# A change to a kernel

A Trainium2 kernel in raw Bass. Each change is traced through the code before it is run; then its result is given, and at the end why.

## The inputs

From the reference program:

~~~python
D_MODEL = 1024
BATCH = 1
SEQ = 256
DEPTH = 2
N_MIXERS = 2
N_SSD_LAYERS = (DEPTH + N_MIXERS - 1) // N_MIXERS
N_MLA_LAYERS = DEPTH // N_MIXERS
N_SUBLAYERS = 3
D_FF = 2816
FFN_RES_WEIGHT = 0.5
NORM_EPS = 1e-6
SSD_EXPAND = 2
D_INNER = SSD_EXPAND * D_MODEL
SSD_HEAD_DIM = 64
SSD_HEADS = D_INNER // SSD_HEAD_DIM
SSD_GROUPS = 8
SSD_HEADS_PER_GROUP = SSD_HEADS // SSD_GROUPS
SSD_STATE = 128
SSD_CONV = 5
SSD_CHUNK = 128
SSD_CONV_CH = D_INNER + 2 * SSD_GROUPS * SSD_STATE
SSD_IN = D_INNER + SSD_CONV_CH + 2 * SSD_HEADS
SSD_NORM_GROUP = D_INNER // SSD_GROUPS
MLA_HEADS = 16
MLA_Q_LORA = 384
MLA_KV_LORA = 256
MLA_NOPE = 64
MLA_ROPE = 32
MLA_V = 64
MLA_QK = MLA_NOPE + MLA_ROPE
MLA_IN = MLA_Q_LORA + MLA_KV_LORA + MLA_ROPE
ROPE_THETA = 10000.0
ATTN_Q_BLOCK = 128
MAX_POS_OFFSET = 1024
MIX_WIDTH = D_MODEL
RWKV_WIDTH = MIX_WIDTH // 2
HEAD_SIZE = 64
RWKV_HEADS = RWKV_WIDTH // HEAD_SIZE
DECAY_LORA = 64
AAA_LORA = 64
MV_LORA = 32
GATE_LORA = 128
def setup_inputs(seed=0):
    out = dict(first_inputs(seed))
    for name, value in second_inputs(seed + 1).items():
        if name != "x":
            out[name + "_2"] = value
    return out
def setup_inputs(seed=0):
    import zlib
    import numpy as np
    out = dict(_drawn_inputs(seed))
    spreads = {}
    factors = {'ssd_conv_b': 4.225,
     'ssd_d': 7.223,
     'mla_q_norm_g': 8.0,
     'mla_kv_norm_g': 4.238,
     'mla_q_head_g': 8.0,
     'mla_k_head_g': 8.0,
     'ada_b_2': 5.023,
     'ln1_g_2': 8.0,
     'w_up_2': 64.0,
     'a0_2': 6.565,
     'a_up_2': 7.354,
     'vres_down_2': 8.0,
     'vres_mu_2': 8.0,
     'vres_v0_2': 34.729,
     'vres_up_2': 8.0,
     'k_k_2': 64.0,
     'k_a_2': 8.0,
     'r_k_2': 7.165,
     'lnx_g_2': 64.0,
     'lnx_b_2': 64.0,
     'pool_scale_2': 64.0,
     'ln2_g_2': 64.0,
     'lnf_g_2': 31.035,
     'w0_2': 8.0,
     'peer_q_2': 4.028,
     'peer_keys_2': 4.54,
     'peer_u_2': 4.454,
     'peer_v_2': 3.638}
    for name, (base, spread) in spreads.items():
        noise = np.random.default_rng([zlib.crc32(name.encode()), seed]).standard_normal(out[name].shape)
        drawn = base * np.exp(spread * noise) if base else spread * noise
        out[name] = jnp.asarray(drawn.astype(out[name].dtype))
    for name, factor in factors.items():
        out[name] = (out[name] * factor).astype(out[name].dtype)
    return out
~~~

## The kernel

This version passes the check below. Parts that the changes do not touch are left out, as marked.

~~~python
from contextlib import ExitStack
import numpy as np
import concourse.bass as bass
from concourse import mybir
F32 = mybir.dt.float32
F32R = mybir.dt.float32r
BF16 = mybir.dt.bfloat16
I32 = mybir.dt.int32
U32 = mybir.dt.uint32
ALU = mybir.AluOpType
ACT = mybir.ActivationFunctionType
AX = mybir.AxisListType
P = 128
D = 1024
T = 256
DT = D // P
# ... lines 17 to 23 left out
MH, NOPE, ROPE, QK, MV = 16, 64, 32, 96, 64
# ... lines 25 to 33 left out
NSUB = 10
RING = 4
# ... lines 36 to 38 left out
MOD_GROUPS = {0: (1, 2), 2: (3, 4), 3: (5, 6), 5: (7, 8, 9)}
MOD_RING = 4
# ... lines 41 to 68 left out
def ring_plan():
    count, last = [0] * (RING + MORE), [None] * (RING + MORE)
    slot, held, before, at, cycle = [], [], [], 0, range(RING)
# ... lines 72 to 102 left out
IN_PARTS = (0, 1, 2, 3, 5, 6, 7, 8, 9)
# ... lines 104 to 108 left out
def dve_step(what, l):
    return len(RW_DVE) * l + RW_DVE.index(what) + 1
# ... lines 111 to 122 left out
ARENA_FREE = {BASE["ffn", f] + RING - 1: 8 * s for f, s in ((1, 2), (3, 5))}
# ... lines 124 to 137 stand in the diff
        ("pool_scale", 8), ("vres_mu", 1), ("vres_v0", 4), ("freq", 1),
# ... lines 139 to 142 left out
NCOLS = _cols()
CONSTS = {}
def _consts():
    n = 0
    for name, k in [("ident", P), ("ones", P), ("iota", P), ("half", P), ("mask4", 4 * P), ("maskn", 2 * P),
# ... lines 148 to 150 left out
    return n
# ... lines 152 to 158 stand in the diff
    "ssd_exp", "ssd_m", "ssd_y", "ssd_yev", "ssd_ysq", "ssd_ysum", "ssd_rs", "ssd_inv", "ssd_bc", "ssd_yn", "ssd_yhi", "ssd_ylo",
# ... lines 160 to 168 left out
    "pe_oh", "pe_w", "pe_wev", "pe_gelu", "pe_gated",
# ... lines 170 to 176 stand in the diff
        sem = {n: ctx.enter_context(nc.semaphore(n)) for n in SIGNALS}
        slot_full = [ctx.enter_context(nc.semaphore(f"slot_full_{i}")) for i in range(RING + MORE)]
        mod_full = [ctx.enter_context(nc.semaphore(f"mod_full_{i}")) for i in range(MOD_RING)]
        def sb_twice(name, shape, parts):
            with nc.sbuf_tensor(name, shape, F32) as whole:
                pass
            return whole, [sb(f"{name}_{i}", p, dt) for i, (p, dt) in enumerate(parts)]
        ring, (ring_lo,) = sb_twice("ring", [P, RING, 1024], [([P, RING, 1024], F32R)])
        whi = sb("weights_hi", [P, WS, 1024], F32R)
        with nc.sbuf_tensor("arena", [P, 128, 256], F32) as AR:
            pass
        sb("arena_low", [P, 30, 256])
        more_lo = sb("more_lo", [P, MORE, 1024], F32R)
        sb("arena_high", [P, 128 - 30 - 4 * MORE, 256])
        x = sb("x", [P, DT, T])
        h, (h_lo,) = sb_twice("h", [P, DT, T], [([P, DT, T], F32R)])
        hh, (h_hi,) = sb_twice("hh", [P, DT, T], [([P, DT, T], F32R)])
        vfirst = sb("vfirst", [P, 4, T])
        cols = sb("cols", [P, NCOLS])
        kept = sb("kept", [P, KEPT])
# ... lines 197 to 203 stand in the diff
        small, (gat_hi, _) = sb_twice("small", [P, 5, T], [([P, 4, T], F32R), ([P, T], F32)])
        ijg, rs, rv = small[:, 0:3, :], small[:, 3, :], small[:, 4, :]
        PS = ctx.enter_context(nc.psum_tensor("psum", [P, 8, 512], F32))
# ... lines 207 to 210 left out
        def raw(n):
            s = SLOT[n]
            if s < RING:
                return ring[:, s, :]
            return AR[:, 30 + 4 * (s - RING):34 + 4 * (s - RING), :].rearrange("p a b -> p (a b)")
# ... lines 216 to 219 left out
        def col(name, k=0, n=1):
            return cols[:, COLS[name] + k:COLS[name] + k + n]
        def const(name):
            s, n = CONSTS[name]
            return consts_d[:, s:s + n]
        def flat(v):
            return v.rearrange("p a b -> p (a b)")
        def bc(v, n):
            return v.rearrange("p (a b) -> p a b", b=1).to_broadcast([v.shape[0], v.shape[1], n])
        def rep(v, n):
            return v[:, None, :].to_broadcast([v.shape[0], n, v.shape[1]])
        EV, n_ev = {}, 0
        for name, count in (("ssd_in", len(SSD_ORDER)), ("mla_in", 6), (("mix_in", 0), 18),
                            (("peer_q", 0), 16), (("mix_in", 1), 19), (("peer_q", 1), 16)):
# ... lines 234 to 246 stand in the diff
        NST = AR[:, 29, 0:128].rearrange("p (a b) -> p a b", a=TT)
        XTOK = words(30, 46).rearrange("p (a b) -> p a b", a=TT)
        YHI, YLO = (more_lo[:, 4 * i:4 * i + 4, :].rearrange("p a b -> p (a b)").rearrange("p (k t) -> p k t", k=16) for i in range(2))
        CBS = words(94, 118).rearrange("p (g c) -> p g c", g=SSD_GROUPS)
# ... lines 251 to 269 left out
        STAT = AR[:, 30, :]
# ... lines 271 to 313 left out
        SELI = words(109, 110)
        SMX = words(110, 111)
        WALL = words(0, 128).rearrange("p (t j) -> p t j", t=T)
        OHI, OHJ = (work[:, 1024 * i:1024 * (i + 1)].rearrange("p (b t n) -> p b t n", b=2, t=4) for i in range(2))
        block = ctx.enter_context(nc.Block())
        @block.sync
        def _(sp):
            def act_store(l, j):
                sp.wait_ge(sem["pe_gelu"], NK * l + j + 1)
                sp.dma_start(acts_d[j], (rs, rv)[j % 2]).then_inc(sem[f"act_stored_{j % 2}"], 16)
            def act_back(l, j):
                sp.wait_ge(sem[f"act_stored_{j % 2}"], 16 * (NK // 2 * l + j // 2 + 1))
                if j < 4:
                    sp.wait_ge(sem["pe_w"], T // 4 * (l + 1))
                else:
                    sp.wait_ge(sem["pe_gated"], NK * l + j - 3)
                sp.dma_start(sil[:, j % 4, :], acts_d[j]).then_inc(sem[f"act_back_{j % 4}"], 16)
            sp.dma_start(cols[:, :], cols_d).then_inc(sem["loads"], 16)
            sp.dma_start(x[:, :, :], x_d).then_inc(sem["loads"], 16)
            sp.dma_start(kept[:, :], consts_d[:, 0:KEPT]).then_inc(sem["loads"], 16)
            for n in range(NBLOCKS):
                if BEFORE[n] is not None:
                    sp.wait_ge(sem["block_used"], BEFORE[n] + 1)
                if n in ARENA_FREE:
                    sp.wait_ge(sem["x_upd"], ARENA_FREE[n])
# ... lines 339 to 342 left out
                sp.dma_start(raw(n), stream[n]).then_inc(slot_full[SLOT[n]], 16)
                if n in UV and 4 <= m < NK + 4:
                    act_store(l, m - 4)
            sp.wait_ge(sem["out_ready"], DT)
            sp.dma_start(out_d, h[:, :, :]).then_inc(sem["out_done"], 16)
            sp.wait_ge(sem["out_done"], 16)
        @block.tensor
        def _(pe):
# ... lines 351 to 382 stand in the diff
                    mm = pe.matmul(PS[:, 2, 0:T], ones, SQ[:, d, :], start=(d == 0), stop=(d == DT - 1))
# ... lines 384 to 393 left out
            def columns_in_parts(out, w, wl):
                for d in range(DT):
                    for p, (lhs, rhs) in enumerate(((w, h_hi), (w, h_lo), (wl, h_hi))):
                        mm = pe.matmul(out, lhs[:, d, :], rhs[:, d, :], start=(d == 0 and p == 0), stop=(d == DT - 1 and p == 2))
                mm.then_inc(sem["block_used"], 1)
            def front(s, outs):
# ... lines 400 to 405 left out
                for d in range(DT):
# ... lines 407 to 410 left out
                for d in range(DT):
                    rounded(*third, last[1], last[2], d)
                for k, ((w, _), out, _) in enumerate(blocks + [(third, *last[1:])]):
                    for d in range(DT):
                        if k == 0:
# ... lines 416 to 422 stand in the diff
                        mm = pe.matmul(acc[:, d, :], lhs[:, d, :], rhs, start=False, stop=False, skip_group_check=True)
                mm.then_inc(sem["block_used"], 1)
            def ffn(s, f):
                base = BASE["ffn", f]
                front(s, ((PS[:, 0, 0:T], True), (PS[:, 0, T:2 * T], False), (PS[:, 1, 0:T], True)))
                for k in range(1, FT):
                    if k >= 2:
                        pe.wait_ge(sem["ffn_a"], FT * f + k - 1)
# ... lines 431 to 437 stand in the diff
                    pe.wait_ge(sem["gate_lo"], GATES["ffn", f] + j + 1)
                    rows_in_parts(w, wl, gat_hi[:, j % 2, :], gat_lo[:, j % 4, :])
            def project(first, count, ev, width=P, rows=0):
                if ev + PRIME > 0:
                    pe.wait_ge(sem["proj_evac"], ev + PRIME)
                def one(k, i):
                    w = arrived(first + k, i)
                    pe.wait_ge(sem["proj_evac"], i * 8 + (ev + k - 1 + PRIME))
                    for d in range(DT):
                        mm = pe.matmul(PS[rows:rows + width, k % 2, 0:T], w[:, d, 0:width],
                                       h[:, d, :], start=(d == 0), stop=(d == DT - 1))
                    mm.then_inc(sem["block_used"], 1)
# ... lines 450 to 455 left out
            def out_project(first, rhs, ktiles=8):
                for d in range(DT):
                    for b in range(ktiles // 8):
# ... lines 459 to 462 left out
                        mm.then_inc(sem["block_used"], 1)
            def ssd():
# ... lines 465 to 473 left out
                for p in range(3, last):
                    w, wl = parts(b0 + p)
                    if p >= 4:
                        pe.wait_ge(sem["proj_evac"], ev + p - 3)
# ... lines 478 to 485 stand in the diff
                            mm = pe.transpose(PS[:, 4, tt * 64:(tt + 1) * 64], DT0[0:64, tt * P:(tt + 1) * P], ident[0:64, 0:64])
# ... lines 487 to 496 left out
                    if p in (31, 36, 42, 47):
                        turn_x((31, 36, 42, 47).index(p))
# ... lines 499 to 557 left out
                for k in range(8):
                    pe.wait_ge(sem["ssd_ylo"], k + 1)
                    for d, (w, wl) in enumerate(first):
# ... lines 561 to 563 left out
                        if k == 7:
                            mm.then_inc(sem["block_used"], 1)
                for b in range(2):
                    for d in range(3 - 3 * b, DT):
# ... lines 568 to 574 left out
                        mm.then_inc(sem["block_used"], 1)
            def mla():
# ... lines 577 to 583 left out
                mm.then_inc(sem["block_used"], 1)
# ... lines 585 to 663 left out
            def rwkv(l):
                first, L = BASE["mix_in", l], 2 + l
                front(6 + 2 * l, [(PS[:, bank, 0:T], True) for bank in (0, 1, 6)])
                for p in range(3, 16 + L):
                    w, wl = parts(first + p)
# ... lines 669 to 675 stand in the diff
                            for m in range(4):
# ... lines 677 to 854 left out
            def peer(l):
# ... lines 856 to 896 left out
                with pe.Fori(0, NK // 4) as i:
                    for k in range(4):
                        w, wl = parts(v0 + k, i)
                        pe.wait_ge(sem["gate_lo"], i * 4 + (GATES["uv", l] + k + 1))
# ... lines 901 to 910 stand in the diff
                for s, stage in ((3 * i, lambda: ffn(3 * i, 2 * i)), (3 * i + 1, ssd if i == 0 else mla),
# ... lines 912 to 918 left out
            norm_sum(NSUB)
        @block.scalar
        def _(act):
            chain = [0]
            def link(ins):
                chain[0] += 1
                ins.then_inc(sem["act_chain"], 1)
                act.wait_ge(sem["act_chain"], chain[0])
            def ready(n, i=0):
                act.wait_ge(sem["block_used"], i * STEP + (n + 1))
            def norm_squares(s):
# ... lines 930 to 934 left out
                act.activation(rs[:, :], PS[:, 2, 0:T], ACT.Sqrt, bias=eps[:, 0:1], scale=1.0 / D).then_inc(sem["norm_sqrt"], 1)
                act.activation(rv[:, :], PS[:, 2, 0:T], ACT.Identity, bias=eps[:, 0:1], scale=1.0 / D).then_inc(sem["norm_sqrt"], 1)
            def shift(s):
                for d in range(DT):
                    act.wait_ge(sem["norm_scaled"], 8 * s + d + 1)
                    to = h_hi if s in IN_PARTS else h
                    act.activation(to[:, d, :], h[:, d, :], ACT.Identity, bias=modc[:, s, d:d + 1], scale=1.0)\
                       .then_inc(sem["h_ready"], 1)
            def split_hi(n, i=0):
                act.wait_ge(slot_full[SLOT[n]], i * 16 + HELD[n] * 16)
# ... lines 945 to 950 stand in the diff
                for k in range(FT):
                    split_hi(base + 2 * k + 4)
# ... lines 953 to 958 stand in the diff
                gate_hi(0)
# ... lines 960 to 965 left out
            def ssd():
                b0, o0, last = BASE["ssd_in"], BASE["ssd_out"], len(SSD_ORDER)
                split_hi(b0 + 3)
                def conv_out(xi):
                    j = SSD_ORDER[SSD_X[xi]][1]
                    act.wait_ge(sem["conv_step"], 4 * xi + 4)
                    act.activation(XBC[:, j, :], CVA[:, xi % 4, :], ACT.Silu, bias=col("conv_b", j), scale=1.0)\
# ... lines 973 to 978 left out
                for p, (kind, k) in enumerate(SSD_ORDER):
                    ready(b0 + p)
                    bank = PS[:, p % 4, 0:T]
                    if kind == "dt":
                        act.activation(AUX, bank, ACT.Abs, bias=col("dt_bias"), scale=1.0)
                        act.activation(DTF, bank, ACT.Relu, bias=col("dt_bias"), scale=1.0).then_inc(sem["proj_evac"], 1)
                    elif kind == "z":
                        act.activation(Z[:, k, :], bank, ACT.Silu).then_inc(sem["proj_evac"], 1)
                    else:
# ... lines 988 to 990 left out
                        act.activation(CVA[:, xi % 4, :], bank, ACT.Copy, scale=col("conv_w", CONV * k + 2)).then_inc(sem["proj_evac"], 1)
# ... lines 992 to 1021 left out
                def main(hd):
# ... lines 1023 to 1027 left out
                    act.activation(e[:, T:2 * T], b, ACT.Exp, bias=NST[:, 1, 32 + hd:33 + hd], scale=1.0).then_inc(sem["ssd_main"], 1)
                def other(hd):
# ... lines 1030 to 1032 left out
                    act.activation(e[:, 640:768], f[:, P:T], ACT.Exp, bias=NST[:, 1, hd:hd + 1], scale=1.0).then_inc(sem["ssd_exp"], 1)
# ... lines 1034 to 1040 left out
                act.activation(rs, PS[:, 0, 0:T], ACT.Sqrt, bias=eps[:, 0:1], scale=1.0 / 256).then_inc(sem["ssd_rs"], 1)
                act.activation(rv, PS[:, 0, 0:T], ACT.Identity, bias=eps[:, 0:1], scale=1.0 / 256).then_inc(sem["ssd_rs"], 1)
# ... lines 1043 to 1049 left out
            def mla():
# ... lines 1051 to 1090 left out
                for n in range(MH + 1):
                    if n < MH:
# ... lines 1093 to 1095 left out
                        for q in range(TT):
                            e = act.activation(PROB[:, n % 2, q, :], PS[:, n % 2, q * T:(q + 1) * T], ACT.Exp,
                                               bias=STAT[:, 8 * n + 2 + q:8 * n + 3 + q], scale=QK ** -0.5,
                                               accum_out=STAT[:, 8 * n + 4 + q:8 * n + 5 + q])
# ... lines 1100 to 1106 left out
            def rwkv(l):
# ... lines 1108 to 1116 left out
                for p in range(16 + L):
# ... lines 1118 to 1131 left out
                    elif p == L + 3:
                        act.wait_ge(sem["rw_lora"], 3 * l + 1)
                        for m in range(4):
                            e = act.activation(LD[:, m, :], PS[:, 2 + m // 2, (m % 2) * T:(m % 2 + 1) * T], ACT.Sigmoid,
                                               bias=col("w0", 4 * l + m), scale=1.0)
                        e.then_inc(sem["rw_act"], 1)
                    elif p == L + 4:
                        act.wait_ge(sem["rw_lora"], 3 * l + 2)
                        for m in range(4):
                            e = act.activation(AA[:, m, :], PS[:, 4 + m // 2, (m % 2) * T:(m % 2 + 1) * T], ACT.Sigmoid,
                                               bias=col("a0", 4 * l + m), scale=1.0)
# ... lines 1143 to 1148 left out
                    elif p == L + 7:
                        if l == 1:
                            act.wait_ge(sem["rw_vres"], 1)
                            for m in range(4):
                                e = act.activation(VS[:, m, :], PS[:, 2 + m // 2, (m % 2) * T:(m % 2 + 1) * T], ACT.Sigmoid,
                                                   bias=col("vres_v0", m), scale=1.0)
# ... lines 1155 to 1224 left out
            def peer(l):
# ... lines 1226 to 1255 left out
                def gate_hi(k, i):
                    act.wait_ge(sem["pe_gated"], i * 4 + (NK * l + k + 1))
                    act.wait_ge(sem["block_used"], i * 4 + (v0 + k - 3))
# ... lines 1259 to 1265 left out
                gate_hi(3, NK // 4 - 1)
# ... lines 1267 to 1273 stand in the diff
                        split_hi(FIRST[s] + p)
                norm_squares(s)
                if s in IN_PARTS and s not in EARLY:
# ... lines 1277 to 1279 left out
                if s in (0, 2, 3, 5):
                    ffn((0, 2, 3, 5).index(s))
                elif s == 1:
                    ssd()
                elif s == 4:
                    mla()
                elif s % 2 == 0:
# ... lines 1287 to 1291 left out
        def _(dve):
            chain = [0]
            def link(ins):
                chain[0] += 1
                ins.then_inc(sem["dve_chain"], 1)
                dve.wait_ge(sem["dve_chain"], chain[0])
            def ready(n):
                dve.wait_ge(sem["block_used"], n + 1)
# ... lines 1300 to 1302 left out
            def refine(r, v, t, done=None):
# ... lines 1304 to 1306 left out
                if done is None:
# ... lines 1308 to 1364 stand in the diff
                dve.wait_ge(sem["norm_sqrt"], 2 * s + 1)
# ... lines 1366 to 1372 stand in the diff
                       .then_inc(sem["norm_scaled" if s < NSUB else "out_ready"], 1)
                if s in IN_PARTS:
                    if s and s not in EARLY:
# ... lines 1376 to 1383 stand in the diff
                        split_lo(FIRST[s + 1] + p)
                for d in range(DT):
                    ready(last(d | 1))
                    dve.scalar_tensor_tensor(x[:, d, :], acc[:, d, :], modc[:, s, 16 + d:17 + d], x[:, d, :], ALU.mult, ALU.add)\
                       .then_inc(sem["x_upd"], 1)
            def split_lo(n, i=0):
                dve.wait_ge(sem["block_hi"], i * 4 + (NTH[n] + 1))
                dve.tensor_tensor(low(n), raw(n), whi[:, NTH[n] % WS, :].bitcast(F32), ALU.subtract)\
                   .then_inc(sem["block_lo"], 1)
            def rest_of_h(s):
                for d in range(DT):
                    dve.wait_ge(sem["h_ready"], 8 * s + d + 1)
                    dve.scalar_tensor_tensor(h_lo[:, d, :], h[:, d, :], modc[:, s, d:d + 1], h_hi[:, d, :].bitcast(F32), ALU.add,
                                             ALU.subtract).then_inc(sem["h_lo"], 1)
            def ffn(f):
# ... lines 1399 to 1401 left out
                def products(block):
                    total = 24 * len(MOD_GROUPS[s])
                    for m in range(ahead[0], min(total, (block + 1) * total // (3 * FT - 8))):
                        mod_products(s, m)
# ... lines 1406 to 1413 stand in the diff
                    dve.wait_ge(sem["block_used"], base + 2 * k + 2)
# ... lines 1415 to 1430 left out
            def ssd():
                b0, o0, last = BASE["ssd_in"], BASE["ssd_out"], len(SSD_ORDER)
                def conv(p, xi, tile):
                    o, src = CVA[:, xi % 4, :], PS[:, p % 4, 0:T]
                    dve.wait_ge(sem["proj_evac"], EV["ssd_in"] + p + 1 + PRIME)
                    for k, j in enumerate((0, 1, 3, 4)):
# ... lines 1437 to 1439 left out
                        dve.scalar_tensor_tensor(o[:, to], src[:, at], col("conv_w", CONV * tile + j), o[:, to], ALU.mult, ALU.add)\
                           .then_inc(sem["conv_step"], 1)
                for p, (kind, k) in enumerate(SSD_ORDER):
# ... lines 1443 to 1450 stand in the diff
                    elif p == 8:
# ... lines 1452 to 1456 left out
                    elif p == 11:
# ... lines 1458 to 1463 left out
                    elif p == 15:
# ... lines 1465 to 1580 left out
            def rwkv(l):
# ... lines 1582 to 1584 left out
                for p in range(16 + L):
                    n = order[p]
                    if not 14 <= n < 18:
# ... lines 1588 to 1591 left out
                        mu = col("vres_mu")[0:32, :] if n == 18 else col("mu", 14 * l + n)
                        dve.wait_ge(sem["proj_evac"], EV["mix_in", l] + p + 1 + PRIME)
                        link(dve.tensor_tensor(dif, z[:, 0:T], z[:, 1:1 + T], ALU.subtract))
# ... lines 1595 to 1602 stand in the diff
                        for m in range(2 * (p - L - 4), 2 * (p - L - 4) + 2):
# ... lines 1604 to 1606 left out
                    elif p == L + 8:
                        dve.wait_ge(sem["rw_kksum"], l + 1)
                        dve.tensor_scalar(rv, PS[:, 4, 0:T], 1e-24, None, ALU.max).then_inc(sem["rw_dve"], 1)
                    elif p == L + 9:
                        dve.wait_ge(sem["rw_act"], act_step("f", l))
                        dve.tensor_tensor(flat(K_), flat(K_), flat(S1), ALU.mult).then_inc(sem["rw_dve"], 1)
                    elif p == L + 10:
# ... lines 1614 to 1715 left out
            def peer(l):
# ... lines 1717 to 1796 left out
                dve.tensor_tensor(sm, tf, tf[:, :, 0:1].to_broadcast([P, 16, 16]), ALU.subtract).then_inc(sem["pe_top"], 1)
# ... lines 1798 to 1820 left out
                def gated(k, i, first=False):
                    dve.wait_ge(sem[f"act_back_{k % 4}"], i * 16 + (16 * (NK // 4 * l + k // 4 + 1)))
                    if not first:
                        dve.wait_ge(sem["block_used"], i * 4 + (v0 + k - 3))
# ... lines 1825 to 1844 left out
            dve.wait_ge(sem["inits"], 4)
            dve.wait_ge(sem["loads"], 48)
# ... lines 1847 to 1863 left out
            normed(NSUB)
        @block.gpsimd
        def _(pool):
            chain = [0]
            def link(ins):
                chain[0] += 1
                ins.then_inc(sem["pool_chain"], 1)
                pool.wait_ge(sem["pool_chain"], chain[0])
            def mod_loads(f):
                if f == 0:
# ... lines 1874 to 1879 stand in the diff
                with pool.Fori(0, blocks // MOD_RING - 1) as i:
# ... lines 1881 to 1886 stand in the diff
            pool.wait_ge(sem["aux_loads"], 16)
            pool.tensor_copy(CMB, CMASK).then_inc(sem["inits"], 1)
            pool.wait_ge(sem["loads"], 48)
            pool.tensor_copy(IDB[:, :], ident).then_inc(sem["inits"], 1)
# ... lines 1891 to 1898 left out
            pool.dma_start(ANG[:, 0, :].bitcast(I32), pos_d[0:1, :].to_broadcast([QK, T])).then_inc(sem["mla_pos"], 16)
            pool.dma_start(WUQ, wuq_d).then_inc(sem["mla_w"], 16)
            pool.dma_start(WUKV, wukv_d).then_inc(sem["mla_w"], 16)
# ... lines 1902 to 1905 left out
            for l in range(2):
                L = 2 + l
                pool.wait_ge(sem["x_upd"], 8 * (6 + 2 * l))
                pool.dma_start(RC, consts_d[:, CONSTS["mask4"][0]:CONSTS["mask4"][0] + RCN]).then_inc(sem["rw_w"], 16)
                pool.dma_start(WUP, lora_d[l]).then_inc(sem["rw_w"], 16)
                pool.dma_start(GUP, gup_d[l]).then_inc(sem["rw_w"], 16)
                pool.dma_start(POOLW, pool_d[l]).then_inc(sem["rw_w"], 16)
                if l == 1:
                    pool.dma_start(VUP[0:32, :], vup_d).then_inc(sem["rw_w"], 16)
# ... lines 1915 to 1957 left out
                pool.dma_start(KEYS, keys_d[l]).then_inc(sem["pe_keys"], 16)
def _columns(v, n):
    return np.ascontiguousarray(v.reshape(n, P).T)
# ... lines 1961 to 1970 left out
def _constants():
# ... lines 1972 to 1982 left out
    before, upto = i[:, None] < i[None, :], i[:, None] <= i[None, :]
# ... lines 1984 to 1996 left out
    put("causal", np.concatenate([np.where(i[:, None] <= i[None, :], 0, NEG), np.where(i[:, None] >= i[None, :], 0, NEG)],
                                 axis=1).astype(np.float32))
    pos = np.arange(1, T + 1, dtype=np.float32)
    put("ssd", np.concatenate([i[:, None] % 64 == i[None, 0:64]] + [np.broadcast_to(i[None, 0:32] % 2 == k, (P, 32)) for k in range(2)],
                              axis=1).astype(np.float32))
    put("recip", np.broadcast_to(np.concatenate([1.0 / np.minimum(pos, w) for w in (2, 4, 8, 16)]).astype(np.float32), (P, 4 * T)))
    return c
def kernel(**inputs):
    import concourse.bacc as bacc
# ... lines 2006 to 2013 stand in the diff
        for s in range(2):
            b = BASE["ffn", 2 * i + s]
            stream[b:b + 2 * FT:2] = _blocks(a["ffn_w_gate"][i, s])
            stream[b + 1:b + 2 * FT:2] = _blocks(a["ffn_w_up"][i, s])
            stream[b + 2 * FT:b + 3 * FT] = a["ffn_w_down"][i, s].reshape(FT, P, 1024)
    put("mod0", mods[:24])
    w = a["ssd_w_in"][0]
    first = {"z": 0, "xbc": ZT, "dt": ZT + XBCT}
    put("ssd_in", _blocks(np.concatenate([w, w[:, DIN + 4096:]], axis=1))[[first[kind] + k for kind, k in SSD_ORDER]])
    put("ssd_out", _blocks(a["ssd_w_out"][0])[[2 * d + b for b in range(2) for d in range(DT)]])
    put("mla_in", _blocks(a["mla_w_in"][0]))
    put("mla_out", _blocks(a["mla_w_out"][0]))
    for l in range(2):
        w = a["w_in_2"][l]
        put(("mix_in", l), _blocks(w if l == 0 else np.concatenate([w, a["vres_down_2"][0]], axis=1))[mix_order(l)])
# ... lines 2029 to 2031 left out
        u = a["peer_u_2"][l].reshape(NK, NK, 8, P).transpose(1, 3, 2, 0).reshape(NK, P, 1024)
        v = a["peer_v_2"][l].reshape(NK, NK, D).transpose(1, 0, 2)
        stream[b:b + NK] = u
        stream[b + NK:b + 2 * NK] = v
    freq = np.zeros(QK, np.float32)
# ... lines 2037 to 2043 stand in the diff
        "conv_w": a["ssd_conv_w"][0].reshape(CONV, XBCT, P).transpose(2, 1, 0).reshape(P, XBCT * CONV),
        "conv_b": _columns(a["ssd_conv_b"], XBCT), "ssd_d": _columns(np.repeat(a["ssd_d"][0], 64), ZT),
        "ssd_g": _columns(a["ssd_norm_g"], ZT), "q_norm": _columns(a["mla_q_norm_g"], 3),
        "kv_norm": _columns(a["mla_kv_norm_g"], 2), "q_head": _square(a["mla_q_head_g"]), "k_head": _square(a["mla_k_head_g"]),
        "mu": _columns(a["mu_shift_2"], 28), "w0": _columns(a["w0_2"], 8), "a0": _columns(a["a0_2"], 8),
        "k_k": _columns(a["k_k_2"], 8), "k_a": _columns(a["k_a_2"], 8), "r_k": _columns(a["r_k_2"], 8),
        "lnx_g": _columns(a["lnx_g_2"], 8), "lnx_b": _columns(a["lnx_b_2"], 8), "pool_scale": _columns(a["pool_scale_2"], 8),
        "vres_mu": _square(a["vres_mu_2"]), "vres_v0": _columns(a["vres_v0_2"], 4), "freq": _square(freq),
    }
    cols = np.concatenate([parts[n] for n in COLS], axis=1).astype(np.float32)
    ukv = a["mla_w_ukv"][0].reshape(2, P, MH, 2, 64).transpose(1, 0, 3, 2, 4).reshape(P, 2, 2048)
    arrays = {
        "stream": stream, "mod_weights": mods[24:], "columns": cols, "constants": _constants(),
        "x_in": a["x"][0].reshape(T, DT, P).transpose(2, 1, 0),
# ... lines 2058 to 2063 stand in the diff
        "gate_up": a["g_up_2"], "vres_up": a["vres_up_2"][0],
# ... lines 2065 to 2069 left out
    out = nc.dram_tensor("out", (P, DT, T), F32, kind="ExternalOutput").ap()
    build(nc, *aps, out)
    r = run(nc, [arrays], core_ids=[0])
    return np.ascontiguousarray(r.results[0]["out"].transpose(2, 1, 0).reshape(1, T, D))
~~~

## The check

Each version is built for the chip and then run in the instruction-level simulator with its race detector on. The run must end, and the outputs must be finite and agree with the reference within bounds. A version can fail by a data race, a semaphore race, a deadlock, NaN or inf, wrong values, a read of memory that it has not written, or a refusal by the build. The simulator fills memory that was never written with NaN and refuses most reads of bytes that still belong to an earlier tile. The race detector takes semaphore waits and drains, with what follows from them, as order. Queue order serves between TensorE's matmuls and transposes, except in the row-tile case below; on another engine it does not order a compute instruction's write after an earlier compute instruction's read, whatever the distance. It also counts as data races, when nothing orders them, two engines on one PSUM bank and 32-partition quadrant, reads included; two matmuls from different row tiles of one tiling mode into one bank and quadrant; and two Pool instructions in which different Q7 cores both read or both write the same 16 partitions, the cores being counted from each operand's start partition. A wait on an engine's compute instruction covers its earlier compute instructions. Most reads of SBUF or PSUM bytes last written under another tensor's name are refused, padding included.

## Change 1, to the kernel above

~~~diff
--- before.py
+++ after.py
@@ -124,14 +124,12 @@
 FIRST = {0: BASE["ffn", 0], 1: BASE["ssd_in"], 2: BASE["ffn", 1], 3: BASE["ffn", 2], 5: BASE["ffn", 3], 6: BASE["mix_in", 0],
          7: BASE["peer_q", 0], 8: BASE["mix_in", 1], 9: BASE["peer_q", 1]}
 EARLY = (1, 3, 6)
-MOD_NOW, MOD_LATER = {0: 1, 1: 3, 3: 5}, {0: 2, 1: 4, 3: 6, 4: 7, 6: 8}
-def mod_groups(s):
-    return (0,) if s == 0 else MOD_GROUPS.get(s - 1, ())
+COND_LOADS = (0, 1, 3)
 COLS = {}
 def _cols():
     n = 0
     for name, k in [
-        ("c", 8), ("c_2", 8), ("norm_g", 48), ("b_mod", 144), ("ada_b", 96), ("ln1", 16), ("ln2", 16), ("lnf", 8),
+        ("norm_g", 48), ("b_mod", 144), ("ada_b", 96), ("ln1", 16), ("ln2", 16), ("lnf", 8),
         ("dt_bias", 1), ("a_log", 1), ("conv_w", XBCT * CONV), ("conv_b", XBCT), ("ssd_d", ZT), ("ssd_g", ZT),
         ("q_norm", 3), ("kv_norm", 2), ("q_head", 1), ("k_head", 1),
         ("mu", 28), ("w0", 8), ("a0", 8), ("k_k", 8), ("k_a", 8), ("r_k", 8), ("lnx_g", 8), ("lnx_b", 8),
@@ -152,7 +150,7 @@
 NCONST = _consts()
 KEPT = 4 * P
 SIGNALS = (
-    "block_used", "loads", "aux_loads", "inits", "cond_ready", "mod_acc", "mod_sum", "mod_cols",
+    "block_used", "loads", "aux_loads", "inits", "cond_ready", "cond_rows", "mod_acc",
     "norm_sq", "norm_sum", "mla_latvar", "mla_var", "norm_sqrt", "norm_scaled", "h_ready", "x_upd",
     "ffn_silu", "ffn_a", "proj_evac", "act_chain", "dve_chain", "pool_chain", "out_done", "out_ready",
     "conv_step", "conv_silu", "ssd_abs", "ssd_w", "ssd_ln", "ssd_dt", "ssd_tr", "ssd_xtok", "ssd_cb", "ssd_cb_sb", "ssd_main", "ssd_seg",
@@ -170,7 +168,7 @@
     "act_stored_0", "act_stored_1", "act_back_0", "act_back_1", "act_back_2", "act_back_3",
     "h_lo", "block_hi", "block_lo", "gate_hi", "gate_lo",
 )
-def build(nc, stream, mods, cols_d, consts_d, x_d, pos_d, wuq_d, wukv_d, keys_d, pool_d, lora_d, gup_d, vup_d, acts_d, out_d):
+def build(nc, stream, mods, cols_d, consts_d, x_d, pos_d, wuq_d, wukv_d, cond_d, keys_d, pool_d, lora_d, gup_d, vup_d, acts_d, out_d):
     with ExitStack() as ctx:
         def sb(name, shape, dt=F32):
             return ctx.enter_context(nc.sbuf_tensor(name, shape, dt))
@@ -197,7 +195,6 @@
         ident, ones, iota, half = (kept[:, i * P:(i + 1) * P] for i in range(4))
         zeros = sb("zeros", [P, P], BF16)
         eps = sb("eps", [P, 4])
-        cond = sb("cond", [P, 16])
         modc = sb("modc", [P, NSUB, 24])
         omk = sb("one_minus_k_a", [P, 8])
         work, (_, gat_lo) = sb_twice("work", [P, 2048], [([P, 1024], F32), ([P, 4, T], F32R)])
@@ -234,13 +231,13 @@
             EV[name] = n_ev
             n_ev += count
         PRIME = 4
-        MODSUM = AR[:, 66:102, :].rearrange("p a b -> p (a b)").rearrange("p (n k) -> p n k", n=9)
+        def words(a, b):
+            return AR[:, a:b, :].rearrange("p a b -> p (a b)")
+        COND, PRODUCT = (words(a, a + 8).rearrange("p (n k) -> p n k", n=2) for a in (62, 70))
         MODRING = [AR[:, a:a + 4, :].rearrange("p a b -> p (a b)") for a in (22, 26, 106, 110)]
         Z, XS, BM, CM = AR[:, 0:16, :], AR[:, 62:78, :], AR[:, 78:86, :], AR[:, 86:94, :]
         XBC = AR[:, 62:94, :]
         Y = AR[:, 78:94, :]
-        def words(a, b):
-            return AR[:, a:b, :].rearrange("p a b -> p (a b)")
         CVA = AR[:, 16:20, :]
         EXB = words(16, 25).rearrange("p (a b) -> p a b", a=3)
         SF, DTF, AF, AUX = (AR[:, 25 + i, :] for i in range(4))
@@ -351,32 +348,6 @@
             def arrived(n, i=0):
                 pe.wait_ge(slot_full[SLOT[n]], i * (STEP // RING * 16) + HELD[n] * 16)
                 return raw(n).rearrange("p (k c) -> p k c", k=8)
-            def mod_sums(s, j, part):
-                for m in part:
-                    mm = pe.matmul(PS[:, 7, j * 24 + m:j * 24 + m + 1], MODSUM[:, 3 * j + m // 8, m % 8 * P:(m % 8 + 1) * P],
-                                   ones[:, 0:1], start=True, stop=True)
-                return mm
-            def mod_now(s):
-                if s not in MOD_NOW:
-                    return
-                if s == 0:
-                    pe.wait_ge(sem["block_used"], 24)
-                else:
-                    pe.wait_ge(sem["mod_acc"], 24 * s)
-                mod_sums(s, 0, range(16)).then_inc(sem["mod_sum"], 1)
-            def mod_later(s):
-                if s not in MOD_LATER:
-                    return
-                groups = mod_groups(s)
-                pe.wait_ge(sem["mod_cols"], MOD_LATER[s] - 1)
-                if s:
-                    pe.wait_ge(sem["mod_acc"], 24 * groups[-1])
-                for j, g in enumerate(groups):
-                    mm = mod_sums(s, j, range(16 if g == s else 0, 24))
-                mm.then_inc(sem["mod_sum"], 1)
-            def mod_read(s):
-                if s in MOD_LATER:
-                    pe.wait_ge(sem["mod_cols"], MOD_LATER[s])
             def norm_sum(s):
                 for d in range(DT):
                     pe.wait_ge(sem["norm_sq"], 8 * s + d + 1)
@@ -416,7 +387,6 @@
                             pe.wait_ge(sem["h_lo"], at + d + 1)
                         mm = pe.matmul(out, w[:, d, :], h_lo[:, d, :], start=False, stop=d == DT - 1, skip_group_check=True)
                     mm.then_inc(sem["block_used"], 1)
-                mod_later(s)
             def rows_in_parts(w, wl, hi, lo):
                 for d in range(DT):
                     for lhs, rhs in ((w, hi), (w, lo), (wl, hi)):
@@ -431,7 +401,6 @@
                     for half_ in range(1 if k == 1 else 0, 2):
                         w, wl = parts(base + 2 * k + half_)
                         columns_in_parts(PS[:, k % 2, half_ * T:(half_ + 1) * T], w, wl)
-                mod_read(s)
                 open_acc()
                 for j in range(FT):
                     w, wl = parts(base + 2 * FT + j)
@@ -478,8 +447,6 @@
                         if p - 4 in SSD_X:
                             pe.wait_ge(sem["conv_step"], 4 * SSD_X.index(p - 4) + 4)
                     columns_in_parts(PS[:, p % 4, 0:T], w, wl)
-                    if p == 6:
-                        mod_read(1)
                     if p == 20:
                         pe.wait_ge(sem["ssd_dt"], 1)
                         for tt in range(TT):
@@ -669,7 +636,6 @@
                     pe.wait_ge(sem["proj_evac"], EV["mix_in", l] + p - 1 + PRIME)
                     columns_in_parts(PS[:, p % 2, 0:T], w, wl)
                     if p == L + 2:
-                        mod_read(6 + 2 * l)
                         pe.wait_ge(sem["rw_w"], 64 + 80 * l)
                         pe.wait_ge(sem["rw_act"], act_step("lo", l))
                         for k, (lhs, rhs) in enumerate(((WUP[0:64, :], LO[0:64, :]), (WUP[64:128, :], LO[64:128, :]), (GUP, GD))):
@@ -901,10 +867,6 @@
                         rows_in_parts(w, wl, gat_hi[:, k, :], gat_lo[:, k, :])
             def begin(s):
                 norm_sum(s)
-                mod_now(s)
-                if s not in IN_PARTS:
-                    mod_later(s)
-                    mod_read(s)
             pe.wait_ge(sem["inits"], 4)
             pe.wait_ge(sem["loads"], 48)
             for i in range(2):
@@ -945,6 +907,10 @@
                 if LAST_OF_SLOT[n] is not None:
                     act.wait_ge(sem["block_used"], i * 4 + (LAST_OF_SLOT[n] + 1))
                 act.activation(whi[:, NTH[n] % WS, :], raw(n), ACT.Copy).then_inc(sem["block_hi"], 1)
+            def silu_of_cond(f):
+                act.wait_ge(sem["cond_rows"], 16 * (COND_LOADS.index(f) + 1))
+                for n in range(2):
+                    act.activation(COND[:, n, :], COND[:, n, :], ACT.Silu).then_inc(sem["cond_ready"], 1)
             def ffn(f):
                 base = BASE["ffn", f]
                 split_hi(base + 3)
@@ -953,6 +919,8 @@
                     act.wait_ge(sem["block_used"], base + 2 * k + 2)
                     act.activation(sil[:, k % 4, :], PS[:, k % 2, 0:T], ACT.Silu).then_inc(sem["ffn_silu"], 1)
                     split_hi(base + 2 * k + 5)
+                    if k == 0 and f in COND_LOADS[1:]:
+                        silu_of_cond(f)
                 def gate_hi(j):
                     act.wait_ge(sem["ffn_a"], FT * f + j + 1)
                     act.activation(gat_hi[:, j % 2, :], ATF[:, j, :], ACT.Copy).then_inc(sem["gate_hi"], 1)
@@ -1267,7 +1235,7 @@
             act.sem_inc(sem["proj_evac"], PRIME)
             act.wait_ge(sem["inits"], 4)
             act.wait_ge(sem["loads"], 48)
-            act.activation(cond[:, :], cols[:, 0:16], ACT.Silu).then_inc(sem["cond_ready"], 1)
+            silu_of_cond(0)
             for s in range(NSUB):
                 if s and s in IN_PARTS:
                     for p in range(3 if s in EARLY else 2):
@@ -1308,57 +1276,37 @@
                     link(last)
                 else:
                     last.then_inc(sem[done], 1)
+            def product(block, g, m):
+                return dve.scalar_tensor_tensor(PRODUCT[:, m % 2, :], block, 1.0, COND[:, 0 if g < 6 else 1, :], ALU.mult, ALU.mult,
+                                                accum_out=modc[:, g, m:m + 1])
             def first_products():
                 dve.wait_ge(sem["cond_ready"], 1)
                 for n in range(24):
-                    t, d = divmod(n, 8)
                     dve.wait_ge(slot_full[SLOT[n]], HELD[n] * 16)
-                    w, out = raw(n), MODSUM[:, t, :]
-                    if d == 0:
-                        ins = dve.tensor_scalar(out, w, cond[:, 0:1], None, ALU.mult)
-                    else:
-                        dve.wait_ge(sem["block_used"], n)
-                        ins = dve.scalar_tensor_tensor(out, w, cond[:, d:d + 1], out, ALU.mult, ALU.add)
-                    ins.then_inc(sem["block_used"], 1)
+                    if n >= 2:
+                        dve.wait_ge(sem["block_used"], n - 1)
+                    product(raw(n), 0, n).then_inc(sem["block_used"], 1)
+                dve.wait_ge(sem["block_used"], 24)
+                mod_columns(0)
             def mod_products(f, m):
-                t, d = divmod(m, 8)
-                n = 24 * (MOD_GROUPS[f][0] - 1) + m
-                c, slot, out = cond[:, (0 if MOD_GROUPS[f][t // 3] < 6 else 8) + d:][:, 0:1], MODRING[n % MOD_RING], MODSUM[:, t, :]
+                g, n = MOD_GROUPS[f][m // 24], 24 * (MOD_GROUPS[f][0] - 1) + m
+                if m == 0:
+                    dve.wait_ge(sem["cond_ready"], {0: 2, 2: 4, 3: 4, 5: 6}[f])
                 dve.wait_ge(mod_full[n % MOD_RING], (n // MOD_RING + 1) * 16)
-                if d == 0:
-                    ins = dve.tensor_scalar(out, slot, c, None, ALU.mult)
-                else:
-                    dve.wait_ge(sem["mod_acc"], n)
-                    ins = dve.scalar_tensor_tensor(out, slot, c, out, ALU.mult, ALU.add)
-                ins.then_inc(sem["mod_acc"], 1)
-            def mod_bias(s, a, b):
-                return col("b_mod", 24 * s + a, b - a) if s < 6 else col("ada_b", 24 * (s - 6) + a, b - a)
-            def mod_scale(s):
+                if n >= 2:
+                    dve.wait_ge(sem["mod_acc"], n - 1)
+                product(MODRING[n % MOD_RING], g, m % 24).then_inc(sem["mod_acc"], 1)
+                if m % 24 == 23:
+                    dve.wait_ge(sem["mod_acc"], n + 1)
+                    mod_columns(g)
+            def mod_columns(s):
+                bias = col("b_mod", 24 * s, 24) if s < 6 else col("ada_b", 24 * (s - 6), 24)
                 g = col("norm_g", 8 * s, 8) if s < 6 else col("ln1" if s % 2 == 0 else "ln2", 8 * ((s - 6) // 2), 8)
-                link(dve.scalar_tensor_tensor(modc[:, s, 8:16], modc[:, s, 8:16], 1.0, g, ALU.add, ALU.mult))
-            def mod_gate(s):
+                m = modc[:, s, :]
+                link(dve.tensor_tensor(m, m, bias, ALU.add))
+                link(dve.scalar_tensor_tensor(m[:, 8:16], m[:, 8:16], 1.0, g, ALU.add, ALU.mult))
                 if s in (0, 2, 3, 5):
-                    link(dve.tensor_scalar(modc[:, s, 16:24], modc[:, s, 16:24], 0.5, None, ALU.mult))
-            def mod_now(s):
-                if s not in MOD_NOW:
-                    return
-                dve.wait_ge(sem["mod_sum"], MOD_NOW[s])
-                dve.tensor_tensor(modc[:, s, 0:16], PS[:, 7, 0:16], mod_bias(s, 0, 16), ALU.add).then_inc(sem["mod_cols"], 1)
-                dve.wait_ge(sem["mod_cols"], MOD_NOW[s])
-                mod_scale(s)
-            def mod_later(s):
-                if s not in MOD_LATER:
-                    return
-                dve.wait_ge(sem["mod_sum"], MOD_LATER[s])
-                for j, g in enumerate(mod_groups(s)):
-                    a = 16 if g == s else 0
-                    ins = dve.tensor_tensor(modc[:, g, a:24], PS[:, 7, 24 * j + a:24 * j + 24], mod_bias(g, a, 24), ALU.add)
-                ins.then_inc(sem["mod_cols"], 1)
-                dve.wait_ge(sem["mod_cols"], MOD_LATER[s])
-                for g in mod_groups(s):
-                    if g != s:
-                        mod_scale(g)
-                    mod_gate(g)
+                    link(dve.tensor_scalar(m[:, 16:24], m[:, 16:24], 0.5, None, ALU.mult))
             def normed(s):
                 if s in EARLY:
                     split_lo(FIRST[s] + 2)
@@ -1366,7 +1314,6 @@
                 link(dve.reciprocal(rs[:, :], rs[:, :]))
                 dve.wait_ge(sem["norm_sqrt"], 2 * s + 2)
                 refine(rs[:, :], rv[:, :], SQ[:, 0, :])
-                mod_now(s)
                 for d in range(DT):
                     g = modc[:, s, 8 + d:9 + d] if s < NSUB else col("lnf", d)
                     dve.scalar_tensor_tensor(h[:, d, :], x[:, d, :], g, rs[:, :], ALU.mult, ALU.mult)\
@@ -1376,8 +1323,6 @@
                         split_lo(FIRST[s] + 2)
                     rest_of_h(s)
                     split_lo(FIRST[s] + 3)
-                elif s < NSUB:
-                    mod_later(s)
             def residual(s, last):
                 if s + 1 in FIRST:
                     for p in range(2):
@@ -1406,8 +1351,6 @@
                         ahead[0] = m + 1
                 for k in range(FT):
                     split_lo(base + 2 * k + 4)
-                    if k == 1:
-                        mod_later(s)
                     if k:
                         products(2 * k)
                     dve.wait_ge(sem["ffn_silu"], FT * f + k + 1)
@@ -1443,8 +1386,6 @@
                     if kind == "xbc":
                         conv(p, SSD_X.index(p), k)
                     split_lo(b0 + p + 4 if p + 4 < last else o0 + p + 4 - last)
-                    if p == 2:
-                        mod_later(1)
                     if p == 4:
                         dve.wait_ge(sem["ssd_abs"], 1)
                         dve.tensor_scalar(SF, AUX, 1.0, None, ALU.add).then_inc(sem["ssd_w"], 1)
@@ -1595,8 +1536,6 @@
                         dve.scalar_tensor_tensor(o, dif, mu, z[:, 1:1 + T], ALU.mult, ALU.add).then_inc(sem["rw_shift"], 1)
                     if p + 4 < 16 + L:
                         split_lo(first + p + 4)
-                    if p == 2:
-                        mod_later(6 + 2 * l)
                     if p in (L + 4, L + 5):
                         dve.wait_ge(sem["rw_w"], 64 + 80 * l)
                         dve.wait_ge(sem["rw_act"], act_step("ld", l))
@@ -1874,6 +1813,8 @@
                     pool.wait_ge(sem["inits"], 4)
                 else:
                     pool.wait_ge(sem["x_upd"], 8 * f)
+                if f in (2, 5):
+                    pool.dma_start(flat(COND), cond_d[0:1, :].to_broadcast([P, 2 * D])).then_inc(sem["cond_rows"], 16)
                 first, blocks = 24 * (MOD_GROUPS[f][0] - 1), 24 * len(MOD_GROUPS[f])
                 for slot in range(MOD_RING):
                     pool.dma_start(MODRING[slot], mods[first + slot]).then_inc(mod_full[slot], 16)
@@ -1881,6 +1822,7 @@
                     for slot in range(MOD_RING):
                         pool.wait_ge(sem["mod_acc"], i * MOD_RING + (first + slot + 1))
                         pool.dma_start(MODRING[slot], mods[i * MOD_RING + (first + slot + MOD_RING)]).then_inc(mod_full[slot], 16)
+            pool.dma_start(flat(COND), cond_d[0:1, :].to_broadcast([P, 2 * D])).then_inc(sem["cond_rows"], 16)
             pool.memset(eps[:, 0:1], EPS).then_inc(sem["inits"], 1)
             pool.memset(zeros[:, :], 0.0).then_inc(sem["inits"], 1)
             pool.dma_start(CMASK, const("causal")).then_inc(sem["aux_loads"], 16)
@@ -2006,8 +1948,7 @@
     from concourse.bass_utils import run_bass_kernel_spmd as run
     a = {k: np.asarray(v) for k, v in inputs.items()}
     stream = np.empty((NBLOCKS, P, 1024), np.float32)
-    mods = np.concatenate([a[n][i].reshape(DT, P, -1, D).transpose(2, 0, 1, 3).reshape(-1, P, D)
-                           for n in ("w_mod", "ada_w_2") for i in range(2)])
+    mods = np.concatenate([a[n][i].T.reshape(-1, P, D) for n in ("w_mod", "ada_w_2") for i in range(2)])
     def put(name, blocks):
         stream[BASE[name]:BASE[name] + len(blocks)] = blocks
     for i in range(2):
@@ -2037,7 +1978,7 @@
     inv = (10000.0 ** (-np.arange(0, ROPE, 2, dtype=np.float32) / ROPE)).astype(np.float32)
     freq[NOPE:] = np.concatenate([inv, inv])
     parts = {
-        "c": _columns(a["c"], 8), "c_2": _columns(a["c_2"], 8), "norm_g": _columns(a["norm_g"], 48),
+        "norm_g": _columns(a["norm_g"], 48),
         "b_mod": _columns(a["b_mod"], 144), "ada_b": _columns(a["ada_b_2"], 96), "ln1": _columns(a["ln1_g_2"], 16),
         "ln2": _columns(a["ln2_g_2"], 16), "lnf": _columns(a["lnf_g_2"], 8), "dt_bias": _square(np.tile(a["ssd_dt_bias"].reshape(-1), 2)),
         "a_log": _square(np.tile(a["ssd_a_log"].reshape(-1), 2)),
@@ -2058,6 +1999,7 @@
         "positions": a["positions"],
         "w_uq": a["mla_w_uq"][0].reshape(3, P, MH * QK).transpose(1, 0, 2),
         "w_ukv": ukv,
+        "cond_rows": np.concatenate([a["c"].reshape(1, D), a["c_2"].reshape(1, D)], axis=1),
         "keys": a["peer_keys_2"].reshape(2, 16, NK, P).transpose(0, 3, 1, 2),
         "pool_w": a["pool_w_2"].transpose(0, 2, 1, 3).reshape(2, P, 512),
         "lora_up": np.concatenate([a["w_up_2"], a["a_up_2"]], axis=1),
~~~

### Trace

1. Hunks, in order.
 - Constants: `MOD_NOW`, `MOD_LATER`, `mod_groups` go; `COND_LOADS = (0, 1, 3)` comes; columns `c`, `c_2` leave `cols`.
 - Signals: `mod_sum`, `mod_cols` go, `cond_rows` comes. `build` gains `cond_d` after `wukv_d`.
 - SBUF: `cond` and `MODSUM` go; `COND` is arena 62:70, `PRODUCT` arena 70:78, both viewed [P,2,1024]; `words` moves up.
 - PE: all ones-matmuls into bank 7 and their waits go.
 - ACT: `silu_of_cond`, at the start and in ffn 1 and 3.
 - DVE: row dot products with `accum_out=modc[:, g, m:m+1]`, then `mod_columns`.
 - Pool: three broadcast DMAs into `COND`.
 - Host: `mods` transposed; `cond_rows` array added.

2. Host layout. `a[n][i].T.reshape(-1, P, D)` makes block j hold outputs 128j..128j+127 on partitions and the 1024 inputs along the row. A dot with the conditioning row gives output 128m+p in `modc[p, g, m]`. The old matmul put the sum over k of `MODSUM[k, 3j+m//8, m%8*P+p]` there, which is the same index. Columns 0:8, 8:16, 16:24 remain shift, scale, gate. Each group has 24 blocks, and `mods[:24]`/`mods[24:]` split as before. `cond_rows` is [1,2048], `c` then `c_2`, and `0 if g < 6 else 1` picks the row. The array follows `w_ukv` and precedes `keys`, which matches `cond_d` in the signature.

3. First products. `pool.dma_start(flat(COND), ...)` is Pool's first instruction and waits for nothing. ACT waits `inits` 4, `loads` 48, then `cond_rows` 16, runs two in-place Silus and raises `cond_ready` to 2. DVE waits for 1, which is row 0, and group 0 reads only row 0. At n=0 and n=1 the two `PRODUCT` halves differ. At n=2 the wait is `block_used` 1, so product 0 is finished before half 0 is rewritten. At n=23 the wait is 22, covering product 21. Then `block_used` 24 precedes `mod_columns(0)`. The accumulator columns are therefore complete before `m + bias` reads them.

4. Could PE raise `block_used` before those 24, now that PE no longer waits for 24? PE's `front(0)` increments after matmuls on `h_lo`, behind `pe.wait_ge(sem["h_lo"], at + d + 1)`. DVE signals `h_lo` only in `normed(0)`, after it reads `modc[:, 0]`. The exact call site of `first_products` is among left-out lines, but it had to precede the old `mod_now(0)`. The two incrementers stay ordered.

5. Later products. f=0: n is 0..47; f=2: 48..95; f=3: 96..143; f=5: 144..215. `mod_acc` counts all of them without a gap. Parity of m%24 equals parity of n, since 24 is even, so waiting for n-1 retires product n-2 in the same `PRODUCT` half. At n=0 and 1 the earlier writes are products 22 and 23, retired by `block_used` 24. At m%24 = 23 DVE waits `mod_acc` n+1 and combines. Pool's refill waits `first+slot+1` (first refill of f=2: 49), so product 48 has read its slot. That ring protocol is unchanged.

6. Conditioning counts. `COND_LOADS.index` gives 0, 1, 2 for ffn indices 0, 1, 3, so `cond_rows` waits are 16, 32, 48. Those ffns are s = 0, 2, 5, and Pool reloads at f in (2, 5). `cond_ready` reaches 2, 4, 6, and DVE waits {0: 2, 2: 4, 3: 4, 5: 6}. For s=3 the s=2 rows are reused; ssd is over and mla has not begun. Group 6 in f=3 uses row 1, present because the wait is 4.

7. Deadlock? At s=2 ACT meets `silu_of_cond(1)` after its k=0 work. Pool needs `x_upd` 16, complete after s=1. DVE calls `products` only from k=1, so the k=0 inputs ACT needs do not lie behind the `cond_ready` wait. At s=5 Pool needs 40, the end of s=4. No cycle shows.

8. Arena reuse. `XS` and `XBC` cover 62:78 in ssd, so ACT's conv writes must follow DVE's products. The last product of f=0 is waited by `mod_acc` 48 on DVE, and ACT's conv write waits `conv_step`, raised by later DVE work. Going back, the reload of `COND` waits `x_upd` 16, whose DVE instructions wait on ssd's last output blocks. The same applies to s=5 after mla. All these views are of `AR`, so the name stays the same.

9. Does 62:70 touch the extra weight slots at 30+4i? `raw` puts slot RING+i at `30 + 4 * i`, and `more_lo` covers 30 to 30+4·MORE. `YHI`, `YLO` need MORE of at least 8, ending at 62. With MORE = 9 the range would end at 66, where the old `MODSUM` began. MORE's line is left out, so this cannot be closed. Likewise `CMASK` and `CMB` have unseen places. Nothing printed shows an overlap; `XS` starting at 62 fits 8 slots but does not prove it.

10. Operand legality. `scalar_tensor_tensor` takes two SBUF tensors, both starting at partition 0, so the different-quadrant case of the Trainium skill's vector page does not arise. Its output is fp32 SBUF [P,1024], as are both inputs. The accumulator goes to fp32 `modc`. The same page counts such an op as a main instruction plus an accumulator read; the completion wait precedes any use. The skill does not state which reduction this form applies; a sum is what the code requires.

11. Removed PE waits. `mod_read` protected DVE's reads of bank 7 before `open_acc`. No modulation value lies in PSUM now, so that hazard is gone with them. Earlier residual reads of `acc` are covered by `x_upd`: ACT's squares use the updated x, and PE waits `norm_sq` in `norm_sum`. For s=4 the h chain runs through `norm_scaled` and `h_ready` after the same residual; mla's own waits are left out.

12. `modc` consumers. Group 1 is combined in s=0 and used in s=1; groups 3, 4 in s=2; 5, 6 in s=3; 7 to 9 in s=5. `link` orders the bias, scale and half-gate steps on DVE. ACT reads shifts only after `norm_scaled`, a later DVE signal. Groups occupy separate columns, so a running product does not touch a group in use.

13. Weighing. No certain fault was found. The riskiest access is the `COND` reload over arena 62:70, closed against ssd by `pool.wait_ge(sem["x_upd"], 8 * f)` and against early reads by `cond_rows` and `cond_ready`. The open point is the unseen value of MORE; an overlap there would corrupt or race with `COND`. The forecast is a pass.

Verdict before the run: it passes the check (chance of passing: 73 in 100).

### Result

The version passed the check. It also gave the right result on a Trainium2 chip.

## Why change 1 passed

A near version failed with a data race:

~~~text
RaceCondition: Single-core race (core 0)
WRITE(arena) without proper synchronization with prior op WRITE(arena) which is DVE instruction #2, but this WRITE is only synchronized with DVE instructions through #1.
[cut]
~~~

From that version to this one (the hunks that bear on the fault; 3 others are left out):

~~~diff
--- before.py
+++ after.py
@@ -234,5 +234,5 @@
         def words(a, b):
             return AR[:, a:b, :].rearrange("p a b -> p (a b)")
-        COND, PRODUCT = words(62, 70).rearrange("p (n k) -> p n k", n=2), words(70, 74)
+        COND, PRODUCT = (words(a, a + 8).rearrange("p (n k) -> p n k", n=2) for a in (62, 70))
         MODRING = [AR[:, a:a + 4, :].rearrange("p a b -> p (a b)") for a in (22, 26, 106, 110)]
         Z, XS, BM, CM = AR[:, 0:16, :], AR[:, 62:78, :], AR[:, 78:86, :], AR[:, 86:94, :]
@@ -1279,5 +1278,5 @@
                     last.then_inc(sem[done], 1)
             def product(block, g, m):
-                return dve.scalar_tensor_tensor(PRODUCT, block, 1.0, COND[:, 0 if g < 6 else 1, :], ALU.mult, ALU.mult,
+                return dve.scalar_tensor_tensor(PRODUCT[:, m % 2, :], block, 1.0, COND[:, 0 if g < 6 else 1, :], ALU.mult, ALU.mult,
                                                 accum_out=modc[:, g, m:m + 1])
             def first_products():
@@ -1285,4 +1284,6 @@
                 for n in range(24):
                     dve.wait_ge(slot_full[SLOT[n]], HELD[n] * 16)
+                    if n >= 2:
+                        dve.wait_ge(sem["block_used"], n - 1)
                     product(raw(n), 0, n).then_inc(sem["block_used"], 1)
                 dve.wait_ge(sem["block_used"], 24)
@@ -1293,4 +1294,6 @@
                     dve.wait_ge(sem["cond_ready"], {0: 2, 2: 4, 3: 4, 5: 6}[f])
                 dve.wait_ge(mod_full[n % MOD_RING], (n // MOD_RING + 1) * 16)
+                if n >= 2:
+                    dve.wait_ge(sem["mod_acc"], n - 1)
                 product(MODRING[n % MOD_RING], g, m % 24).then_inc(sem["mod_acc"], 1)
                 if m % 24 == 23:
~~~

The easiest place to break was the discarded output of the new dot products. Every `product` writes 1024 words to `PRODUCT` that nothing reads, and only `accum_out` matters. That makes the buffer look harmless, yet consecutive products on DVE rewrite the same bytes.

The near version had `PRODUCT` as the single `words(70, 74)` and, inside a group, no wait on an earlier product's completion between products, only waits for the weight blocks. Its message names two writes of `arena`, the prior one "DVE instruction #2", with order known only "through #1". The later writer is not named; the pair is likely two successive calls from `first_products`.

The passing version makes two halves, `PRODUCT[:, m % 2, :]`, and waits before reuse: `dve.wait_ge(sem["block_used"], n - 1)` and `dve.wait_ge(sem["mod_acc"], n - 1)`. A count of n-1 means products 0 to n-2 are complete, and product n-2 is the last product to write that half. At the handover, `dve.wait_ge(sem["block_used"], 24)` retires products 22 and 23.

The deciding rule follows from the check, which takes semaphore waits and drains as order, and from the message read with the repair: DVE queue order does not order a write after an earlier write. The Trainium skill's vector page says a same-engine read after write needs a semaphore, but does not state this case. The near version on a chip is not run.

The trace in hindsight. The forecast was right. Steps 3 and 5 decided it: at n=2 the wait is 1, at n=23 it is 22, and parity of m%24 equals parity of n, so each half is rewritten only after product n-2. 

Step 13 ranked the `COND` reload as riskiest, although the near run broke on the product writes that steps 3 and 5 had closed. Step 9 left MORE open because its line is left out; the pass shows no overlap that harms this run. Steps 4 and 11 rested partly on left-out lines: the call site of `first_products` and mla's waits.

To carry over. When a change adds back-to-back VectorE instructions with a throwaway output beside an accumulator, check that a semaphore wait or an explicit drain retires the last writer of that scratch before it is rewritten, even if nobody reads it.
